# A change to a kernel

A Trainium2 kernel in raw Bass. Each change is traced through the code before it is run; then its result is given, and at the end why.

## The inputs

From the reference program:

~~~python
D_MODEL = 1024
BATCH = 1
SEQ = 1024
DEPTH = 2
GRID_W = 64
CTX_LEN = 256
HEAD_DIM = 64
EPS = 1e-6
A_HEADS = 8
A_KV_HEADS = 2
A_GROUP = A_HEADS // A_KV_HEADS
A_Q = A_HEADS * HEAD_DIM
A_KV = A_KV_HEADS * HEAD_DIM
A_IN = A_Q + 2 * A_KV
Q_BLOCK = 128
ROPE_THETA = 10000.0
ROPE_FREQS = HEAD_DIM // 4
B_GROUPS = 8
B_CH = 64
B_WIDTH = B_GROUPS * B_CH
CHUNK = 128
C_HEADS = 8
C_W = C_HEADS * HEAD_DIM
NA_MAX_ROWS = 8
NA_COLS = 16
D_CH = 512
CONV_W = 31
MIX_WIDTH = A_Q + B_WIDTH
EVEN_IN = A_IN + 2 * B_WIDTH
ODD_IN = 3 * C_W + 2 * D_CH
N_EVEN = (DEPTH + 1) // 2
N_ODD = DEPTH // 2
N_EXPERTS = 16
N_GROUPS = 4
EXPERTS_PER_GROUP = N_EXPERTS // N_GROUPS
TOPK_GROUPS = 1
TOP_K = 2
D_EXPERT = 512
MOE_BLOCK = 256
kernel_name = 'hybrid_flow_backbone'
~~~

The reference program's inputs, by name, type and shape:

~~~text
x: float32 [1, 1024, 1024]
c: float32 [1, 1024]
ctx: float32 [1, 256, 1024]
c_ctx: float32 [1024]
router_w: float32 [1024, 16]
router_b: float32 [16]
ada_w: float32 [2, 1024, 6144]
ada_b: float32 [2, 6144]
norm1_g: float32 [2, 1024]
norm2_g: float32 [2, 1024]
ev_w_in: float32 [1, 1024, 1792]
ev_w_out: float32 [1, 1024, 1024]
a_q_norm: float32 [1, 64]
a_k_norm: float32 [1, 64]
b_v_norm: float32 [1, 512]
b_ws: float32 [1, 8, 128, 128]
b_bs: float32 [1, 8, 128]
od_w_in: float32 [1, 1024, 2560]
od_w_out: float32 [1, 1024, 1024]
c_q_norm: float32 [1, 64]
c_k_norm: float32 [1, 64]
c_rpb: float32 [1, 8, 15, 31]
d_dw: float32 [1, 31, 512]
d_dw_b: float32 [1, 512]
d_ln_g: float32 [1, 512]
d_ln_b: float32 [1, 512]
moe_w_gate: float32 [2, 16, 1024, 512]
moe_w_up: float32 [2, 16, 1024, 512]
moe_w_down: float32 [2, 16, 512, 1024]
~~~

## The kernel

This version passes the check below. Parts that the changes do not touch are left out, as marked.

~~~python
from contextlib import ExitStack
import numpy as np
import concourse.bass as bass
from concourse import mybir
F32 = mybir.dt.float32
F32R = mybir.dt.float32r
I32 = mybir.dt.int32
ALU = mybir.AluOpType
ACT = mybir.ActivationFunctionType
AX = mybir.AxisListType
P = 128
D = 1024
KD = D // P
SEQ, CTX = 1024, 256
LT, CT = SEQ // P, CTX // P
NT = LT + CT
HD = 64
GRID_W = 64
# ... lines 19 to 21 left out
BW = 512
# ... lines 23 to 36 left out
def bc(ap, dim, n):
    v = ap.unsqueeze(dim)
    shape = list(v.shape)
    shape[dim] = n
# ... lines 41 to 48 left out
class Phase:
    def __init__(self, nc, name):
        self.nc, self.name, self.ctx, self.sems = nc, name, ExitStack(), []
    def __enter__(self):
        self.ctx.__enter__()
        return self
    def __exit__(self, *a):
        if self.sems:
            self.nc.clear_and_free_semaphores(self.sems)
            self.nc.all_engine_barrier()
        return self.ctx.__exit__(*a)
    def sb(self, name, shape, dt=F32):
        return self.ctx.enter_context(self.nc.sbuf_tensor(f"{self.name}_{name}", shape, dt))
    def alias(self, name, other, shape, dt=F32):
        at = self.nc.lookup_mloc(other).addr
        return self.nc.alloc_sbuf_tensor_at(f"{self.name}_{name}", shape, dt, offset=at)
    def ps(self, name, shape, dt=F32):
        return self.ctx.enter_context(self.nc.psum_tensor(f"{self.name}_{name}", shape, dt))
    def sem(self, name):
        self.sems.append(self.nc.alloc_semaphore(f"{self.name}_{name}"))
        return self.sems[-1]
def as_f32(ap):
    return ap.bitcast(F32)
class ModulationPart:
    COLS = 2 * D
    def __init__(self, ph, k, l, ada_w, ada_b, ring, sets=(0, 1, 2)):
        nc = ph.nc
        self.sets, self.units = sets, len(sets) * KD
        self.nc, self.k, self.l, self.ada_w, self.ada_b, self.RING = nc, k, l, ada_w, ada_b, ring
        self.w = [ph.sb(f"mod_w{i}", [P, self.COLS]) for i in range(ring)]
        self.bias = ph.sb("mod_bias", [P, len(sets), 512])
        self.row = ph.sb("mod_row", [P, len(sets), 512])
        self.acc = [ph.ps(f"mod_acc{s}", [P, 512]) for s in sets]
        self.b_in = ph.sem("mod_b_in")
        self.w_in = [ph.sem(f"mod_w_in{i}") for i in range(ring)]
        self.w_used, self.row_ready, self.stored = ph.sem("mod_w_used"), ph.sem("mod_row_ready"), ph.sem("mod_stored")
# ... lines 85 to 91 left out
    def load(self, eng, a=0, b=None):
# ... lines 93 to 120 left out
def modulation(nc, k, c, c_ctx, ada_w, ada_b, weights):
    with Phase(nc, "mod") as ph:
        part = ModulationPart(ph, k, 0, ada_w, ada_b, 4)
# ... lines 124 to 160 left out
class NormStage:
    def __init__(self, ph, k, l, tiles, src_of, two_streams):
        nc = ph.nc
        self.nc, self.k, self.l, self.tiles, self.src_of = nc, k, l, tiles, src_of
        self.n = len(tiles)
        self.nv = 2 if two_streams else 1
        self.x = [ph.sb(f"x{p}", [P, D]) for p in range(2)]
        self.junk = ph.sb("junk", [P, D], mybir.dt.bfloat16)
        self.ss = ph.sb("ss", [P, 2])
        self.ms = ph.sb("ms", [P, 2])
        self.rstd = ph.sb("rstd", [P, 2])
        self.hf = ph.sb("hf", [P, KD, P])
        self.hi = [ph.sb(f"hi{p}", [P, KD, P], F32R) for p in range(2)]
        self.lo = [ph.sb(f"lo{p}", [P, KD, P], F32R) for p in range(2)]
        self.cols = ph.sb("cols", [P, 3, self.nv, KD])
        self.gain = ph.sb("gain", [P, KD])
        self.col_rows = ph.sb("col_rows", [(2 * self.nv + 1) * KD, P])
        self.pt = [ph.ps(f"pt{h}", [P, 4, P]) for h in range(2)]
        s = ph.sem
        self.x_in = [s("x_in0"), s("x_in1")]
        self.cols_in, self.cols_turned, self.cols_copied, self.cols_ready = s("cols_in"), s("cols_turned"), s("cols_copied"), s("cols_ready")
        self.sq_done, self.ms_done, self.rstd_done, self.xn_done = s("sq_done"), s("ms_done"), s("rstd_done"), s("xn_done")
        self.pt_full, self.hf_ready, self.hi_done, self.lo_done = s("pt_full"), s("hf_ready"), s("hi_done"), s("lo_done")
        self.tile_used = None
    def load_columns(self, sp):
        k, l = self.k, self.l
        for v in range(self.nv):
            for j, what in enumerate((SH1, SC1)):
                at = (2 * v + j) * KD
# ... lines 190 to 264 left out
    def product(self, out, i, w_hi, w_lo, cols):
        a, b = cols
        hi, lo = self.hi[i % 2], self.lo[i % 2]
# ... lines 268 to 272 left out
    def first_products(self, pe, w, outs):
        hi, lo = self.hi[0], self.lo[0]
# ... lines 275 to 282 left out
class CombinedNorm(NormStage):
    def __init__(self, ph, k, l, tiles, src_of):
        NormStage.__init__(self, ph, k, l, tiles, src_of, True)
        self.gate = ph.sb("gate", [P, D])
        self.y = [[ph.sb(f"y{j}{p}", [P, D]) for p in range(2)] for j in range(2)]
        s = ph.sem
        self.gate_in, self.summed, self.gated = s("gate_in"), s("summed"), s("gated")
        self.weighed, self.mixed = s("weighed"), s("mixed")
        self.y_in = [[s(f"y_in{j}{p}") for p in range(2)] for j in range(2)]
        self.stored = [s(f"stored{p}") for p in range(2)]
    def load_gate(self, sp, v):
        if v:
            sp.wait_ge(self.gated, LT)
        sp.dma_start(self.gate[:, :], self.k.mod_d[0, v, G2 * D:(G2 + 1) * D].partition_broadcast(P)).then_inc(self.gate_in, 16)
    def gather(self, pool, i):
        p = i % 2
        if i >= 2:
            pool.wait_ge(self.xn_done, i - 1)
            pool.wait_ge(self.stored[p], 16 * (i // 2))
# ... lines 302 to 318 left out
    def store(self, sp, i):
        sp.wait_ge(self.summed, i + 1)
        sp.dma_start(self.k.x_d[i * P:(i + 1) * P, :], self.y[1][i % 2][:, :]).then_inc(self.stored[i % 2], 16)
# ... lines 322 to 327 left out
        self.nc.scalar.activation(self.junk[:, :], self.y[1][i % 2][:, :], ACT.Square,
                                  accum_out=self.ss[:, i % 2:i % 2 + 1]).then_inc(self.sq_done, 1)
    def scale(self, dve, i):
        dve.wait_ge(self.rstd_done, i + 1)
        self.nc.vector.tensor_scalar(self.x[i % 2][:, :], self.y[1][i % 2][:, :], self.rstd[:, i % 2:i % 2 + 1], None,
                                     ALU.mult).then_inc(self.xn_done, 1)
class SplitWeights:
    def __init__(self, ph, name, chunks, cols, src_of, raw=None, ring=2):
        self.RAW = ring
        self.nc, self.cols, self.src_of = ph.nc, cols, src_of
        self.half = cols // 2
        self.pieces = [(c, h) for c in range(chunks) for h in range(2)]
        self.hi = ph.sb(f"{name}_hi", [P, chunks, cols], F32R)
        self.lo = ph.sb(f"{name}_lo", [P, chunks, cols], F32R)
        self.raw = raw or [ph.sb(f"{name}_raw{i}", [P, self.half]) for i in range(self.RAW)]
        self.raw_in = [ph.sem(f"{name}_raw_in{i}") for i in range(self.RAW)]
        self.hi_done, self.lo_done = ph.sem(f"{name}_hi_done"), ph.sem(f"{name}_lo_done")
    def load(self, sp, a=0, b=None):
        for i, (c, h) in list(enumerate(self.pieces))[a:b]:
            if i >= self.RAW:
                sp.wait_ge(self.lo_done, i - self.RAW + 1)
            sp.dma_start(self.raw[i % self.RAW][:, :], self.src_of(c)[:, h * self.half:(h + 1) * self.half]
                         ).then_inc(self.raw_in[i % self.RAW], 16)
    def round_hi(self, act, a=0, b=None):
        for i, (c, h) in list(enumerate(self.pieces))[a:b]:
            act.wait_ge(self.raw_in[i % self.RAW], 16 * (i // self.RAW + 1))
            self.nc.scalar.activation(self.hi[:, c, h * self.half:(h + 1) * self.half], self.raw[i % self.RAW][:, :],
                                      ACT.Copy).then_inc(self.hi_done, 1)
    def rest_lo(self, dve, a=0, b=None):
        for i, (c, h) in list(enumerate(self.pieces))[a:b]:
            s = slice(h * self.half, (h + 1) * self.half)
            dve.wait_ge(self.hi_done, i + 1)
            self.nc.vector.tensor_tensor(self.lo[:, c, s], self.raw[i % self.RAW][:, :], as_f32(self.hi[:, c, s]),
                                         ALU.subtract).then_inc(self.lo_done, 1)
    def wait_all(self, pe):
        pe.wait_ge(self.lo_done, len(self.pieces))
def even_weights(ph, w_in):
    return SplitWeights(ph, "w", KD, A_IN + 2 * BW, lambda i: w_in[i * P:(i + 1) * P, :], ring=2)
def project_even(nc, k, w, q_norm, k_norm, v_norm, ws, bs, rope):
    with Phase(nc, "pe") as ph:
# ... lines 368 to 397 left out
        S = {x: ph.sem(x) for x in (
            "small_in bs_in rope_ready ws_ready gemm_q gemm_kv gemm_u gemm_v sq_q stat_q rqk_done qn_done v_copied "
            "r1_done r2_done q_ready k_ready q_out0 q_out1 kT_full kT_hi kT_done u_done vz_done sqv_done statv_done rv_done "
            "vn_done mix_full m_ready m_out0 m_out1 chain_v chain_p").split()}
# ... lines 402 to 404 left out
        with nc.Block() as block:
# ... lines 406 to 501 left out
            def _(dve):
# ... lines 503 to 506 left out
                for g in range(2):
                    dve.wait_ge(S["ws_ready"], g + 1)
                    src = (ps_q, ps_u)[g]
# ... lines 510 to 513 left out
                for i in range(NT + 1):
# ... lines 515 to 556 left out
                    if i:
# ... lines 558 to 567 left out
                        nc.vector.tensor_tensor(k.k0_both[HD:P, :, bass.ts(j, P)],
                                                ps_kT[HD:P, 0:2 * P].rearrange("p (g t) -> p g t", g=2),
                                                as_f32(kT_hi[HD:P, :, :]), ALU.subtract).then_inc(S["kT_done"], 1)
# ... lines 571 to 577 left out
            def _(pe):
# ... lines 579 to 602 left out
                for j in range(NT):
# ... lines 604 to 606 left out
                    if j == 0:
                        ns.transposes(pe, 1)
                        ns.first_products(pe, w, ((ps_q[:, :], (0, 512), S["gemm_q"]), (ps_kv[:, 0:256], (512, 768), S["gemm_kv"]),
                                                  (ps_u[:, :], (768, 1280), S["gemm_u"]), (ps_v[:, :], (1280, 1792), S["gemm_v"])))
                        continue
                    ns.product(ps_q[:, :], j, w.hi, w.lo, (0, 512)).then_inc(S["gemm_q"], 1)
# ... lines 613 to 616 left out
                    ns.product(ps_kv[:, 0:256], j, w.hi, w.lo, (512, 768)).then_inc(S["gemm_kv"], 1)
# ... lines 618 to 620 left out
                    ns.product(ps_u[:, :], j, w.hi, w.lo, (768, 1280)).then_inc(S["gemm_u"], 1)
                    if j:
                        pe.wait_ge(S["vz_done"], j)
                    ns.product(ps_v[:, :], j, w.hi, w.lo, (1280, 1792)).then_inc(S["gemm_v"], 1)
                finish(NT - 1)
def conv_weights(ph, w_in, o):
# ... lines 627 to 632 stand in the diff
    def __init__(self, ph, w_in):
        self.w_in = w_in
        self.w_qk = SplitWeights(ph, "w_qk", KD, 2 * BW, lambda i: w_in[i * P:(i + 1) * P, 0:2 * BW])
        self.yT = ph.sb("yT", [P, self.CC, SEQ + 2 * HALO])
        self.taps = ph.sb("taps", [P, self.CC, CONV])
        self.cols = ph.sb("cols", [P, 3, self.CC])
def project_tiles(nc, k, w, o, dw, dw_b, ln_g, ln_b):
    CC = o.CC
    with Phase(nc, "pc") as ph:
        tiles = list(range(NT))
# ... lines 643 to 647 left out
        S = {x: ph.sem('conv_' + x) for x in (
            "taps_in taps_full taps_ready cols_in zero_ready gemm_a gemm_g sg_done y_ready yT_full yT_done").split()}
        h_out = [ph.sem(f"h_out{p}") for p in range(2)]
        ns.tile_used = S["gemm_g"]
        with nc.Block() as block:
            @block.sync
            def _(sp):
# ... lines 655 to 658 left out
                o.w_qk.load(sp, 0, 2)
                ns.store(sp, 0)
                for i in range(NT):
# ... lines 662 to 666 left out
                    for n, src in enumerate((ns.hi, ns.lo)):
                        sp.dma_start(k.hT_d[i, n], as_f32(src[i % 2][:, :, :])).then_inc(h_out[i % 2], 16)
# ... lines 669 to 677 left out
                for p in range(2):
                    sp.wait_ge(ns.stored[p], 16 * NT // 2)
# ... lines 680 to 763 left out
            def _(pe):
# ... lines 765 to 782 left out
                for j in range(1, LT):
# ... lines 784 to 786 left out
                    ns.product(ps_g[:, :], j, w.hi, w.lo, (BW, 2 * BW)).then_inc(S["gemm_a"], 1)
                    transpose_y(j - 1)
                    ns.product(ps_a[:, :], j, w.hi, w.lo, (0, BW)).then_inc(S["gemm_g"], 1)
                transpose_y(LT - 1)
                ns.transposes(pe, NT - 1)
def project_heads(nc, k, w, o, q_norm, k_norm):
    H = BW // HD
    QT, CC = o.QT, o.CC
    NQ = SEQ // QT
    DIAG = {2: 6, 3: 5, 4: 5, 5: 5, 6: 5, 7: 5}
    with Phase(nc, "po") as ph:
        w_v = o.w_in[:, 2 * BW:3 * BW]
        wv_hi, wv_lo = w.hi[:, :, 0:BW], w.lo[:, :, 0:BW]
        wv_raw = [ph.sb(f"wv_raw{i}", [P, BW]) for i in range(2)]
        h_hi, h_lo = ([w.hi[:, :, BW + 2 * P * s + P * n:BW + 2 * P * s + P * (n + 1)] for s in range(2)] for n in range(2))
        acc = ph.alias("acc", w.lo, [P, KD, 2 * BW])[:, :, BW:2 * BW]
# ... lines 803 to 812 left out
        ps_q, ps_k, ps_v, ps_kT, ps_qT = (ph.ps(f"ps_{x}", [P, BW]) for x in ("q", "k", "v", "kT", "qT"))
        ps_c, ps_mu, ps_var = (ph.ps(f"ps_{x}", [P, QT]) for x in ("c", "mu", "var"))
        mu_bank, var_bank = (ps_mu, ps_c), (ps_var, ps_q)
        S = {x: ph.sem('head_' + x) for x in (
# ... lines 817 to 822 stand in the diff
            return 16 * (5 * min(j, LT) + 3 * max(j - LT, 0))
        def first(j):
            return 0 if j < LT else BW
        def per_head(ap):
            return ap.rearrange("p (h d) -> p h d", d=HD)
        def part(q):
            return acc.rearrange("p (c q) t -> p q c t", q=NQ)[:, q]
        with nc.Block() as block:
            @block.sync
            def _(sp):
                def load(j):
                    if j >= 2:
                        sp.wait_ge(S["gemm_v"], j - 1)
                    for n, dst in enumerate((h_hi, h_lo)):
                        sp.dma_start(as_f32(dst[j % 2]), k.hT_d[j, n]).then_inc(h_in[j % 2], 16)
                def store(j):
                    t = slice(j * P, (j + 1) * P)
                    sp.wait_ge(S["kT_done"], j + 1)
                    sp.wait_ge(S["v_copied"], j + 1)
                    parts = [(k.kh_d, k_hi), (k.kl_d, k_lo)]
                    if j < LT:
                        sp.wait_ge(S["qT_done"], j + 1)
                        parts += [(k.qh_d, q_hi), (k.ql_d, q_lo)]
                    for dst, src in parts:
                        sp.dma_start(dst[:, t].rearrange("(c p) t -> p c t", p=P), as_f32(src[:, :, :])).then_inc(S["head_out"], 16)
                    sp.dma_start(k.v_d[t, :], v[:, :]).then_inc(S["head_out"], 16)
                load(0)
                for n, src in enumerate((q_norm, k_norm)):
                    sp.dma_start(gains[:, n, :], src.partition_broadcast(P)).then_inc(S["gains_in"], 16)
# ... lines 852 to 854 left out
                    sp.dma_start(wv_raw[c % 2][:, :], w_v[c * P:(c + 1) * P, :]).then_inc(wv_in[c % 2], 16)
                    if c == 1:
                        load(1)
                for j in range(NT):
# ... lines 859 to 869 stand in the diff
                    act.wait_ge(S["prod_full"], 1)
                    nc.scalar.activation(acc[:, q, :], ps_c[:, :], ACT.Identity, bias=o.cols[:, 0, 0:1]).then_inc(S["prod_done"], 1)
                def square(q):
                    act.wait_ge(S["centred"], q + 1)
                    if q:
                        act.wait_ge(S["var_full"], q)
                    nc.scalar.activation(csq[:, :, :], part(q), ACT.Square).then_inc(S["squared"], 1)
# ... lines 877 to 879 left out
                def silu(q):
                    act.wait_ge(S["normed"], q + 1)
                    for c in range(CC):
                        nc.scalar.activation(acc[:, 2 * c + q, :], acc[:, 2 * c + q, :], ACT.Silu, bias=o.cols[:, 2, c:c + 1],
                                             scale=o.cols[:, 1, c:c + 1]).then_inc(S["silu_done"], 1)
# ... lines 885 to 888 left out
                for j in range(NT):
# ... lines 890 to 893 left out
                    if j < LT:
                        act.wait_ge(S["gemm_q"], j + 1)
                        nc.scalar.activation(sq[:, 0:BW], ps_q[:, :], ACT.Square).then_inc(S["sq_done"], 1)
                    act.wait_ge(S["gemm_k"], j + 1)
# ... lines 898 to 904 left out
                    if j:
                        act.wait_ge(S["head_out"], stored(j))
# ... lines 907 to 918 left out
            def _(pool):
                nc.gpsimd.memset(mean_w[:, :], 1.0 / BW).then_inc(S["consts"], 1)
                nc.gpsimd.memset(eps[:, :], EPS).then_inc(S["consts"], 1)
                for c in range(KD):
                    pool.wait_ge(S["wv_hi"], c + 1)
                    nc.gpsimd.tensor_tensor(wv_lo[:, c, :], wv_raw[c % 2][:, :], as_f32(wv_hi[:, c, :]), ALU.subtract).then_inc(S["wv_lo"], 1)
# ... lines 925 to 937 left out
            def _(dve):
                steps = [(t, c) for t in range(CONV) for c in range(CC)]
                done = [0]
                def convolve(n):
                    for t, c in steps[done[0]:done[0] + n]:
                        n = NQ if c else 1
                        dst, src = acc[:, 2 * c:2 * c + n, :], o.yT[:, c, t:t + n * QT].rearrange("p (q t) -> p q t", q=n)
# ... lines 945 to 1003 left out
            def _(pe):
# ... lines 1005 to 1015 left out
                def product(out, j, w_hi, w_lo, a, by_chunk=False):
                    hi, lo = h_hi[j % 2], h_lo[j % 2]
# ... lines 1018 to 1070 left out
class EvenPlan:
    def __init__(self):
        self.tiles = [0, 1, 2, LT, 3, 4, 5, LT + 1, 6, 7]
        self.steps, self.first, self.last = [], {}, {}
        for i, tile in enumerate(self.tiles):
            for g in range(2):
                self.first[i, g] = len(self.steps)
                self.steps += [(i, g, kt) for kt in self.key_tiles(i)]
                self.last[i, g] = len(self.steps) - 1
        self.events, self.banks, self.drains = [], {}, {}
        self.next_bank, self.uses = 0, [0, 0, 0]
        nt = len(self.tiles)
        for what in self.prepare(0):
            self.event(*what)
        for u in range(2):
            self.event('scores', u)
        for i in range(nt):
            a, b = self.first[i, 0], self.last[i, 1] + 1
            side = self.side_work(i)
            for u in range(a, b):
                for what in [x for at, x in side if self.step_of(at, x, b - a) == u - a]:
                    self.event(*what)
                if u + 2 < len(self.steps):
                    self.event('scores', u + 2)
                self.event('values', u)
                if u in (self.last[i, 0], self.last[i, 1]):
                    self.event('drain', i, self.steps[u][1])
        for _, what in self.finish(nt - 1):
            self.event(*what)
# ... lines 1100 to 1136 left out
class BiasRows:
    PART = 4
    NP = GRID_W // PART
    def __init__(self, rpbs, skews):
        self.rpbs, self.skews = rpbs, skews
    def place(self, ph, k):
        self.nc, self.k = ph.nc, k
        self.bias = [ph.sb(f"bias_rows{i}", [8 * 15, P]) for i in range(2)]
        self.skew = [ph.sb(f"skew{i}", [8 * 15, self.PART, P]) for i in range(2)]
        self.rows = [ph.sb(f"rows{i}", [8 * 15, self.PART, P]) for i in range(2)]
        self.zeroed, self.bias_in, self.made = ph.sem("rows_zeroed"), ph.sem("rows_bias_in"), ph.sem("rows_made")
        self.copied = ph.sem("rows_copied")
        self.skew_in = [ph.sem(f"rows_skew_in{p}") for p in range(2)]
        self.out = [ph.sem(f"rows_out{p}") for p in range(2)]
    def load_skew(self, pool, n):
        i, part = divmod(n, self.NP)
# ... lines 1153 to 1163 left out
    def mask(self, pool, n):
        i, part = divmod(n, self.NP)
# ... lines 1166 to 1177 left out
    def tables(self, o):
        out, k = [], self.k
        for h in range(8):
            for half in range(2):
                s = slice(half * GRID_W, (half + 1) * GRID_W)
                for dst, r0, n in ((k.inner_d[o, h, s, :], (3, 4)[o], 8), (k.edge_d[o, h, s, 0, :], (5, 1)[o] - half, 10),
                                   (k.edge_d[o, h, s, 1, :], (1, 5)[o] - half, 10)):
                    src = bass.AP(k.rows_d.tensor, ((o * 8 + h) * 15 + r0) * GRID_W * P + P // 2 - 1,
                                  [[P - 1, GRID_W], [GRID_W * P, n], [1, GRID_W]])
                    out.append((dst.rearrange("p (s c) -> p s c", s=n), src))
        return out
    def copy(self, eng, n):
# ... lines 1190 to 1193 left out
        dst, src = self.tables(o)[m]
# ... lines 1195 to 1197 left out
def attend_even(nc, k, w_out, bias_rows):
# ... lines 1199 to 1201 left out
    with Phase(nc, "at0") as ph:
# ... lines 1203 to 1229 left out
        S = {n: ph.sem(n) for n in (
            "q_in m_in x_in rows_in rows_ready rw_in rw_hi_done rw_ready ones_ready copied scored exp_done valued drained q_hi q_lo max_done "
            "nmx_zero nmx_done shifted summed aT_ready a_hi a_lo m_hi g_full tmp_ready x_added x_stored sq_done ms_done rstd_done "
            "n_scaled h_ready h_stored h_hi router_full router_copied router_turned router_done zero_ready zeroed").split()}
# ... lines 1234 to 1248 left out
        with nc.Block() as block:
            @block.sync
            def _(sp):
# ... lines 1252 to 1266 left out
                for n, (c, half) in enumerate(w.pieces):
                    if n >= w.RAW:
                        sp.wait_ge(w.lo_done, n - w.RAW + 1)
                    dst, src = w.raw[n % w.RAW], w_rows(c)
# ... lines 1271 to 1396 left out
            def _(dve):
                def split_w(a, b):
                    for n in range(a, b):
                        c, half = w.pieces[n]
                        cols = slice(half * 512, (half + 1) * 512)
# ... lines 1402 to 1406 left out
                for ev in plan.events:
# ... lines 1408 to 1424 left out
                    elif what == 'max':
                        n, pieces = ev[2], plan.max_pieces(i)
                        heads, c, _, size = pieces[n]
# ... lines 1428 to 1430 left out
                        src = ps[:, :, :].rearrange("p c t -> p (c t)")[:, 0:len(heads) * size]
# ... lines 1432 to 1490 left out
            def _(pe):
# ... lines 1492 to 1502 left out
                for ev in plan.events:
# ... lines 1504 to 1511 left out
                    elif what == 'max':
                        heads, _, a, size = plan.max_pieces(i)[ev[2]]
# ... lines 1514 to 1557 left out
                    elif what == 'out':
# ... lines 1559 to 1567 left out
                        cols = slice(half * 512, (half + 1) * 512)
# ... lines 1569 to 1576 left out
                    elif what == 'router':
# ... lines 1578 to 1582 left out
                        split_product(ps_g[0:NE, 0:P], rw_hi, rw_lo, hT_hi, hT_lo, slice(0, P)).then_inc(S["router_full"], 1)
# ... lines 1584 to 1586 left out
class OddPlan:
    def __init__(self):
        self.units = [(h, g) for h in range(8) for g in range(2)]
        self.steps, self.first, self.last = [], {}, {}
        for u, (h, g) in enumerate(self.units):
            self.first[u] = len(self.steps)
            local = self.local(g)
            self.steps += [(u, LT, 0, 4)] + local[:3] + [(u, LT + 1, 0, 4)] + local[3:]
            self.steps[self.first[u]:] = [(u, *s[1:]) for s in self.steps[self.first[u]:]]
            self.last[u] = len(self.steps) - 1
        self.events, self.banks = [], {}
        self.next_bank, self.uses = 0, [0, 0]
        self.added, n = {}, 0
        for s, (u, kt, c0, c1) in enumerate(self.steps):
            if kt < LT:
                n += 1
            self.added[s] = n
        for j in range(4):
            self.event('max', 0, j)
        self.event('shift', 0)
        for s in range(2):
            self.event('scores', s)
        nu = len(self.units)
        for u in range(nu):
            for s in range(self.first[u], self.last[u] + 1):
                at = s - self.first[u]
                for j in [j for j, turn in enumerate((0, 0, 1, 2)) if u + 1 < nu and turn == at]:
                    self.event('max', u + 1, j)
                if u and self.units[u - 1][0] % 2:
                    if 2 <= at < 6:
                        self.event('invert', u - 1, at - 2)
                    if at == 6:
                        self.event('normal', u - 1)
                if u + 1 < nu and at == 4:
                    self.event('shift', u + 1)
                if s % 4 == 3 and s // 4 < 16:
                    self.event('weights', s // 4)
                if s + 2 < len(self.steps):
                    self.event('scores', s + 2)
                self.event('values', s)
            self.event('drain', u)
        for c in range(4):
            self.event('invert', nu - 1, c)
        self.event('normal', nu - 1)
# ... lines 1631 to 1633 left out
    def table(self, g, kt, c0):
        t0 = 2 * (4 * g + c0 - kt)
        if kt in ((2, 3), (4, 5))[g]:
            return 'edge', t0 + (6, 2)[g]
        return 'inner', t0 + 4
    def event(self, what, *a):
        if what in ('max', 'shift'):
            b = self.next_bank
            self.banks[(what, *a)] = (b, self.uses[b])
# ... lines 1643 to 1659 stand in the diff
        mx = [ph.sb(f"mx{g}", [P, 4, 2]) for g in range(2)]
        nmx = ph.sb("nmx", [P, 4 + P])
        sums, total = ph.sb("sums", [P, 2, 512]), ph.sb("total", [P, 2, 512])
        a = ph.sb("a", [P, 512])
# ... lines 1664 to 1666 left out
        S = {n: ph.sem(n) for n in ("filled filled_pool nmx_done shifted scored added exp_done valued drained inverted a_ready a_hi a_lo").split()}
        bias_in, qk_in, rest_in = ([ph.sem(f"{n}{p}") for p in range(2)] for n in ("bias_in", "qk_in", "rest_in"))
# ... lines 1669 to 1671 left out
            b, n = plan.banks[(what, *x)]
            eng.wait_ge(t_full[b], n + 1)
            return ps_t[b], t_read[b]
        def emptied(eng, what, *x):
# ... lines 1676 to 1711 stand in the diff
                    act.dma_start(vo[h][:, :, h, :], k.v_d.rearrange("(t p) (h d) -> h p t d", p=P, d=HD)[h]).then_inc(rest_in[h], 16)
                for ev in plan.events:
                    what, i = ev[0], ev[1]
                    if what == 'scores':
# ... lines 1716 to 1719 left out
                        if kt < LT:
                            act.wait_ge(S["added"], plan.added[s])
                            src = sb[(plan.added[s] - 1) % 2]
                        else:
                            act.wait_ge(S["scored"], s + 1)
                            src = ps_s[s % 2]
                        nc.scalar.activation(pT[s % 3][:, 0:n], src[:, 0:n], ACT.Exp).then_inc(S["exp_done"], 1)
                    elif what == 'shift':
                        h, g = units[i]
                        ps, read = full(act, *ev)
                        nc.scalar.activation(qr[h % 2][HD:HD + 1, g * 512:(g + 1) * 512], ps[0:1, 0:512], ACT.Copy).then_inc(read, 1)
                    elif what == 'weights':
                        w.round_hi(act, i, i + 1)
                    elif what == 'drain':
# ... lines 1734 to 1740 left out
                        if g == 1 and h + 2 < 8:
                            act.dma_start(vo[h % 2][:, :, h % 2, :], k.v_d.rearrange("(t p) (h d) -> h p t d", p=P, d=HD)[h + 2]
                                          ).then_inc(rest_in[h % 2], 16)
                    elif what == 'normal':
                        h, g = units[i]
                        act.wait_ge(S["a_ready"], h // 2 * 2 + g + 1)
                        nc.scalar.activation(k.a_hi[:, h // 2, g * 512:(g + 1) * 512], a[:, :], ACT.Copy).then_inc(S["a_hi"], 1)
            @block.gpsimd
            def _(pool):
                def load_w(n):
                    c, half = w.pieces[n]
                    pool.dma_start(w.raw[n % w.RAW][:, :], w.src_of(c)[:, half * w.half:(half + 1) * w.half]).then_inc(w.raw_in[n % w.RAW], 16)
# ... lines 1753 to 1756 left out
                for ev in plan.events:
                    what, i = ev[0], ev[1]
                    if what == 'weights':
                        c, half = w.pieces[i]
                        cols = slice(half * w.half, (half + 1) * w.half)
# ... lines 1762 to 1767 left out
                    elif what == 'normal':
# ... lines 1769 to 1771 left out
                        if n > 1:
                            pool.wait_ge(S["a_lo"], n - 1)
                            pool.wait_ge(S["a_hi"], n - 1)
                        nc.gpsimd.tensor_tensor(a[:, :], total[:, g, :], sums[:, g, :], ALU.mult).then_inc(S["a_ready"], 1)
                        pool.wait_ge(S["a_hi"], n)
                        c = slice(g * 512, (g + 1) * 512)
                        nc.gpsimd.tensor_tensor(k.a_lo[:, h // 2, c], a[:, :], as_f32(k.a_hi[:, h // 2, c]), ALU.subtract).then_inc(S["a_lo"], 1)
            @block.vector
            def _(dve):
                for p in range(2):
                    nc.vector.memset(as_f32(k1[p][HD:HD + 1, :]), 1.0).then_inc(S["filled"], 1)
# ... lines 1783 to 1899 left out
def output_odd(nc, k, w):
    tiles = range(LT)
    with Phase(nc, "ou1") as ph:
# ... lines 1903 to 1916 left out
        S = {n: ph.sem(n) for n in (
            "rows_in rows_ready rw_in rw_hi_done rw_ready m_hi m_lo g_full tmp_ready x_added sq_done ms_done rstd_done n_scaled h_ready "
            "h_full h_hi h_lo router_full router_copied router_turned router_done").split()}
        m_in, x_in, x_out, h_out = ([ph.sem(f"{n}{p}") for p in range(2)] for n in ("m_in", "x_in", "x_out", "h_out"))
        with nc.Block() as block:
# ... lines 1922 to 1994 left out
            def _(dve):
# ... lines 1996 to 2010 left out
                for i in tiles:
# ... lines 2012 to 2025 left out
                    nc.vector.tensor_scalar(ms[:, p:p + 1], ss[:, p:p + 1], 1.0 / D, EPS, ALU.mult, ALU.add).then_inc(S["ms_done"], 1)
# ... lines 2027 to 2036 left out
            def _(pe):
# ... lines 2038 to 2060 left out
                for i in tiles:
                    p, t = i % 2, slice(i * P, (i + 1) * P)
                    for half in range(2):
                        cols = slice(half * 512, (half + 1) * 512)
                        if i >= 2:
                            pe.wait_ge(S["tmp_ready"], 2 * (i - 2) + half + 1)
                        for c in range(KD):
                            if c == 4:
                                pe.wait_ge(S["m_lo"], i + 1)
                            hi, lo = (k.a_hi[:, c, t], k.a_lo[:, c, t]) if c < 4 else (m_hi[p][:, c - 4, :], m_lo[p][:, c - 4, :])
                            for n, (l, r) in enumerate(((hi, w.hi), (hi, w.lo), (lo, w.hi))):
                                mm = nc.tensor.matmul(ps_g[p][half][:, :], l, r[:, c, cols], start=(c == 0 and n == 0),
# ... lines 2073 to 2079 left out
                        scores(i - 1)
                route(LT - 1)
                turn(LT - 2)
                scores(LT - 1)
# ... lines 2084 to 2089 stand in the diff
        raw = RawWeights(ph, t['moe_w_gate'][l], t['moe_w_up'][l], t['moe_w_down'][l])
        route(nc, k, l, nt, raw, t['k_lower'], t['k_count'], t['k_token'], t['ada_w'], t['ada_b'])
        experts(nc, k, l, raw, nt)
class RawWeights:
    def __init__(self, ph, w_gate, w_up, w_down):
        self.gate, self.up, self.down = w_gate, w_up, w_down
        self.gu = [ph.sb(f"gu{p}", [P, KD, 2 * F]) for p in range(2)]
        self.d = ph.sb("d", [P, KF, D])
        self.gu_in, self.d_in = [ph.sem(f"gu_in{p}") for p in range(2)], ph.sem("d_in")
# ... lines 2099 to 2105 left out
def route(nc, k, l, nt, raw, lower, count, token, ada_w, ada_b):
    with Phase(nc, f"ro{l}") as ph:
        aff, sel = ph.sb("aff", [P, nt, NE]), ph.sb("sel", [P, nt, NE])
        bias = ph.sb("bias", [P, NE])
        low = ph.sb("low", [P, P])
# ... lines 2111 to 2121 left out
        before = ph.sb("before", [P, nt, NE])
# ... lines 2123 to 2127 left out
        dest = ph.sb("dest", [P, 2, nt])
        ps_before, ps_total = ph.ps("ps_before", [P, nt * NE]), ph.ps("ps_total", [P, nt * NE])
        consts_in, bias_in, aff_done, chain_v = ph.sem("consts_in"), ph.sem("bias_in"), ph.sem("aff_done"), ph.sem("chain_v")
# ... lines 2131 to 2133 left out
        part = ModulationPart(ph, k, 1, ada_w, ada_b, 12) if l == 0 else None
        with nc.Block() as block:
            @block.sync
            def _(sp):
                sp.dma_start(bias[:, :], k.router_b.partition_broadcast(P)).then_inc(consts_in, 16)
                sp.dma_start(low[:, :], lower).then_inc(consts_in, 16)
# ... lines 2140 to 2248 left out
def experts(nc, k, l, raw, nt):
    most = max_blocks(nt)
    with Phase(nc, f"ex{l}") as ph:
# ... lines 2252 to 2255 left out
        at, nil = (ph.sb(x, [P, 1], I32) for x in ("at", "nil"))
# ... lines 2257 to 2265 left out
        S = {n: ph.sem(n) for n in "slots_in slots_float slots_full slots_ready at_ready x_in g_full gu_full silu_done h_ready h_full h_hi h_lo x_hi gu_hi_done gu_ready d_hi_done d_ready y_out".split()}
# ... lines 2267 to 2286 left out
        def per_block(eng, e, turn):
            count, first = block_range(eng, e)
# ... lines 2289 to 2560 left out
def constants():
# ... lines 2562 to 2573 left out
    for query, key in ((col, col + x - (P // 2 - 1)), (col + x - (P // 2 - 1), col)):
        first = np.clip(query - 8, 0, GRID_W - 16)
# ... lines 2576 to 2581 left out
def build(nc, t, out, stop=None):
    k = Kit()
    k.norm1_g, k.norm2_g, k.router_w, k.router_b = t['norm1_g'], t['norm2_g'], t['router_w'], t['router_b']
    def dram(name, shape, dt=F32):
# ... lines 2586 to 2595 left out
    k.kh_d, k.kl_d = dram("kh_d", [BW, NT * P]), dram("kl_d", [BW, NT * P])
    k.qh_d, k.ql_d = dram("qh_d", [BW, SEQ]), dram("ql_d", [BW, SEQ])
# ... lines 2598 to 2600 left out
    k.edge_d, k.inner_d = dram("edge_d", [2, 8, P, 2, 10 * GRID_W]), dram("inner_d", [2, 8, P, 8 * GRID_W])
# ... lines 2602 to 2607 left out
    with ExitStack() as ctx:
# ... lines 2609 to 2621 left out
        with ExitStack() as keep:
            k.k0_both = keep.enter_context(nc.sbuf_tensor("k0_both", [P, 2, NT * P], F32R))
            k.v0 = keep.enter_context(nc.sbuf_tensor("v0", [P, NT, A_KV], F32))
            with Phase(nc, "pw") as ph:
# ... lines 2626 to 2634 left out
        if stop == 'at0':
            return k
        with ExitStack() as keep:
            moe(nc, k, keep, 0, t, NT)
            if stop == 'moe0':
                return k
            with Phase(nc, "cv") as shared:
                o = OddShared(shared, t['od_w_in'][0])
                with Phase(nc, "cw") as ph:
                    w = conv_weights(ph, t['od_w_in'][0], o)
                    project_tiles(nc, k, w, o, t['d_dw'][0], t['d_dw_b'][0], t['d_ln_g'][0], t['d_ln_b'][0])
# ... lines 2646 to 2655 stand in the diff
        with ExitStack() as keep:
            moe(nc, k, keep, 1, t, LT)
            combine(nc, k, 1, LT)
    return k
def kernel(**inputs):
    import concourse.bacc as bacc
    from concourse.bass_utils import run_bass_kernel_spmd
    nc = bacc.Bacc("TRN2", target_bir_lowering=False, num_devices=1)
    arrays, t = {}, {}
    back = {'k_rpb_back': np.ascontiguousarray(np.asarray(inputs['c_rpb'])[:, :, ::-1, ::-1])}
    for name, a in [(n, np.ascontiguousarray(inputs[n])) for n in _INS] + list(constants().items()) + list(back.items()):
        arrays[f"in_{name}"] = a
        t[name] = nc.dram_tensor(f"in_{name}", a.shape, mybir.dt.from_np(a.dtype), kind="ExternalInput").ap()
    out = nc.dram_tensor("out_0", (1, SEQ, D), F32, kind="ExternalOutput").ap()
# ... lines 2670 to 2672 left out
~~~

## The check

Each version is built for the chip and then run in the instruction-level simulator with its race detector on. The run must end, and the outputs must be finite and agree with the reference within bounds. A version can fail by a data race, a semaphore race, a deadlock, NaN or inf, wrong values, a read of memory that it has not written, or a refusal by the build. The simulator fills memory that was never written with NaN and refuses most reads of bytes that still belong to an earlier tile. The race detector takes semaphore waits and drains, with what follows from them, as order. Queue order serves between TensorE's matmuls and transposes, except in the row-tile case below; on another engine it does not order a compute instruction's write after an earlier compute instruction's read, whatever the distance. It also counts as data races, when nothing orders them, two engines on one PSUM bank and 32-partition quadrant, reads included; two matmuls from different row tiles of one tiling mode into one bank and quadrant; and two Pool instructions in which different Q7 cores both read or both write the same 16 partitions, the cores being counted from each operand's start partition. A wait on an engine's compute instruction covers its earlier compute instructions. Most reads of SBUF or PSUM bytes last written under another tensor's name are refused, padding included.

## Change 1, to the kernel above

~~~diff
--- before.py
+++ after.py
@@ -627,6 +627,51 @@
     raw = ph.alias("raw", o.w_qk.lo, [P, 8, BW])
     return SplitWeights(ph, "w", KD, 2 * BW, lambda i: w_in[i * P:(i + 1) * P, 3 * BW:5 * BW],
                         raw=[raw[:, i, :] for i in range(8)], ring=8)
+class HeadBuffers:
+    SHAPES = (("kb", [P, NT * P], F32R), ("qb", [P, SEQ], F32R), ("edge", [P, 2, 10 * GRID_W], F32),
+              ("inner", [P, 10 * GRID_W + CT * P], F32), ("qr", [P, SEQ], F32R), ("k1", [P, NT * P], F32R),
+              ("edgeT", [P, 2, 10 * GRID_W], F32), ("innerT", [P, 10 * GRID_W], F32))
+    LOADS = 12
+    def __init__(self, place):
+        for name, shape, dt in self.SHAPES:
+            t = place(name, shape, dt)
+            if name == "kb":
+                self.kb = t
+            elif name == "qb":
+                self.qb = t
+            elif name == "edge":
+                self.edge = t
+            elif name == "inner":
+                self.inner = t
+            elif name == "qr":
+                self.qr = t
+            elif name == "k1":
+                self.k1 = t
+            elif name == "edgeT":
+                self.edgeT = t
+            else:
+                self.innerT = t
+    def load_qk(self, sp, k, h, sem):
+        r = slice(h * HD, (h + 1) * HD)
+        for dst, src in ((self.qb[0:HD, :], k.qh_d), (self.qb[HD:P, :], k.qh_d), (self.kb[0:HD, :], k.kh_d), (self.kb[HD:P, :], k.kl_d)):
+            sp.dma_start(as_f32(dst), src[r, :]).then_inc(sem, 16)
+    def load_rest(self, sp, k, h, sem):
+        r = slice(h * HD, (h + 1) * HD)
+        sp.dma_start(as_f32(self.qr[0:HD, :]), k.ql_d[r, :]).then_inc(sem, 16)
+        sp.dma_start(as_f32(self.k1[0:HD, :]), k.kh_d[r, :]).then_inc(sem, 16)
+    def load_tables(self, sp, k, h, o, sem):
+        inner, edge = ((self.inner, self.edge), (self.innerT, self.edgeT))[o]
+        for half in range(2):
+            s, a = slice(half * GRID_W, (half + 1) * GRID_W), (o + half) * GRID_W
+            sp.dma_start(inner[s, a:a + 8 * GRID_W], k.inner_d[o, h, s, :]).then_inc(sem, 16)
+        sp.dma_start(edge[:, :, :], k.edge_d[o, h]).then_inc(sem, 16)
+def overlay(nc, name, at):
+    where = [at]
+    def place(part, shape, dt):
+        t = nc.alloc_sbuf_tensor_at(f"{name}_{part}", shape, dt, offset=where[0])
+        where[0] += 4 * int(np.prod(shape[1:]))
+        return t
+    return place
 class OddShared:
     QT = 4 * P
     CC = BW // P
@@ -817,6 +862,8 @@
             "gains_in gemm_q gemm_k gemm_v sq_done sums_done stat_done r_done qk_done q_ready k_ready v_copied kT_full kT_hi kT_done "
             "qT_full qT_hi qT_done head_out wv_hi wv_lo consts diag_ready conv_done prod_full prod_done mu_full centred squared "
             "var_full var_ready root_done normed silu_done stored").split()}
+        head = HeadBuffers(overlay(nc, "po_head", k.low))
+        head_in = ph.sem("head_in")
         h_in = [ph.sem(f"h_in{p}") for p in range(2)]
         wv_in = [ph.sem(f"wv_in{p}") for p in range(2)]
         def stored(j):
@@ -859,11 +906,18 @@
                     if j + 2 < NT:
                         load(j + 2)
                     store(j)
+                sp.wait_ge(S["gemm_q"], LT)
+                sp.wait_ge(S["gemm_k"], NT)
+                sp.wait_ge(S["head_out"], stored(NT))
+                head.load_qk(sp, k, 0, head_in)
+                head.load_tables(sp, k, 0, 0, head_in)
+                head.load_rest(sp, k, 0, head_in)
+                head.load_tables(sp, k, 0, 1, head_in)
                 for q in range(NQ):
                     sp.wait_ge(S["silu_done"], CC * (q + 1))
                     sp.dma_start(k.mT_d.rearrange("(c p) t -> p c t", p=P)[:, :, q * QT:(q + 1) * QT], part(q)).then_inc(S["stored"], 16)
                 sp.wait_ge(S["stored"], 16 * NQ)
-                sp.wait_ge(S["head_out"], stored(NT))
+                sp.wait_ge(head_in, 16 * head.LOADS)
             @block.scalar
             def _(act):
                 def take(q):
@@ -1643,17 +1697,15 @@
             self.uses[b] += 1
             self.next_bank = 1 - b
         self.events.append((what, *a))
-def attend_odd(nc, k, w):
+def attend_odd(nc, k, w, first):
     plan = OddPlan()
     units, steps = plan.units, plan.steps
     with Phase(nc, "at1") as ph:
-        kb, k1 = ([ph.sb(f"{n}{p}", [P, NT * P], F32R) for p in range(2)] for n in ("kb", "k1"))
-        qb, qr = ([ph.sb(f"{n}{p}", [P, SEQ], F32R) for p in range(2)] for n in ("qb", "qr"))
+        heads = [first, HeadBuffers(ph.sb)]
+        kb, k1, qb, qr = [x.kb for x in heads], [x.k1 for x in heads], [x.qb for x in heads], [x.qr for x in heads]
+        edge, edgeT = [x.edge for x in heads], [x.edgeT for x in heads]
+        inner, innerT = [x.inner for x in heads], [x.innerT for x in heads]
         vo = [ph.sb(f"vo{p}", [P, NT, 2, HD]) for p in range(2)]
-        edge = [ph.sb(f"edge{p}", [P, 2, 10 * GRID_W]) for p in range(2)]
-        edgeT = [ph.sb(f"edgeT{p}", [P, 2, 10 * GRID_W]) for p in range(2)]
-        inner = [ph.sb(f"inner{p}", [P, 10 * GRID_W + CT * P]) for p in range(2)]
-        innerT = [ph.sb(f"innerT{p}", [P, 10 * GRID_W]) for p in range(2)]
         sb = [ph.sb(f"sb{i}", [P, 512]) for i in range(2)]
         pT = [ph.sb(f"pT{i}", [P, 512]) for i in range(3)]
         junk = [ph.sb(f"junk{i}", [P, 10 * GRID_W + CT * P]) for i in range(2)]
@@ -1676,36 +1728,29 @@
             b, n = plan.banks[(what, *x)]
             eng.wait_ge(t_read[b], n + 1)
         def bias_ready(eng, h):
-            eng.wait_ge(bias_in[h % 2], 16 * 3 * (h // 2 + 1))
+            if h:
+                eng.wait_ge(bias_in[h % 2], 16 * 3 * (h // 2 + h % 2))
         def qk_ready(eng, h):
-            eng.wait_ge(qk_in[h % 2], 16 * 4 * (h // 2 + 1))
+            if h:
+                eng.wait_ge(qk_in[h % 2], 16 * 4 * (h // 2 + h % 2))
         def rest_ready(eng, h):
-            eng.wait_ge(rest_in[h % 2], 16 * 6 * (h // 2 + 1))
+            eng.wait_ge(rest_in[h % 2], 16 * (6 * (h // 2) + (6 if h % 2 else 1)))
         with nc.Block() as block:
             @block.sync
             def _(sp):
-                def tables(h, o, edges, inners, first, sem):
-                    p = h % 2
-                    for half in range(2):
-                        s, a = slice(half * GRID_W, (half + 1) * GRID_W), (first + half) * GRID_W
-                        sp.dma_start(inners[p][s, a:a + 8 * GRID_W], k.inner_d[o, h, s, :]).then_inc(sem[p], 16)
-                    sp.dma_start(edges[p][:, :, :], k.edge_d[o, h]).then_inc(sem[p], 16)
-                for h in range(8):
-                    p = h % 2
+                for h in range(1, 8):
+                    p, b = h % 2, heads[h % 2]
                     if h >= 2:
                         sp.wait_ge(S["nmx_done"], 2 * (h - 2) + 2)
-                        tables(h, 0, edge, inner, 0, bias_in)
+                        b.load_tables(sp, k, h, 0, bias_in[p])
                         sp.wait_ge(S["scored"], plan.last[2 * (h - 2) + 1] + 1)
-                    r = slice(h * HD, (h + 1) * HD)
-                    for dst, src in ((qb[p][0:HD, :], k.qh_d), (qb[p][HD:P, :], k.qh_d), (kb[p][0:HD, :], k.kh_d), (kb[p][HD:P, :], k.kl_d)):
-                        sp.dma_start(as_f32(dst), src[r, :]).then_inc(qk_in[p], 16)
+                    b.load_qk(sp, k, h, qk_in[p])
                     if h < 2:
-                        tables(h, 0, edge, inner, 0, bias_in)
-                    sp.dma_start(as_f32(qr[p][0:HD, :]), k.ql_d[r, :]).then_inc(rest_in[p], 16)
-                    sp.dma_start(as_f32(k1[p][0:HD, :]), k.kh_d[r, :]).then_inc(rest_in[p], 16)
+                        b.load_tables(sp, k, h, 0, bias_in[p])
+                    b.load_rest(sp, k, h, rest_in[p])
                     if h >= 2:
                         sp.wait_ge(S["added"], plan.added[plan.last[2 * (h - 2) + 1]])
-                    tables(h, 1, edgeT, innerT, 1, rest_in)
+                    b.load_tables(sp, k, h, 1, rest_in[p])
             @block.scalar
             def _(act):
                 for h in range(2):
@@ -2084,6 +2129,8 @@
                 turn(LT - 1)
 def moe(nc, k, keep, l, t, nt):
     k.dest = keep.enter_context(nc.sbuf_tensor(f"dest{l}", [P, 2, NT], I32))
+    if l == 0:
+        k.low = nc.lookup_mloc(k.dest).addr
     k.weight = keep.enter_context(nc.sbuf_tensor(f"weight{l}", [P, 2, NT], F32))
     k.blocks = keep.enter_context(nc.sbuf_tensor(f"blocks{l}", [P, 3, NE], I32))
     with Phase(nc, f"mw{l}") as ph:
@@ -2646,10 +2693,12 @@
                     project_heads(nc, k, w, o, t['c_q_norm'][0], t['c_k_norm'][0])
         if stop == 'po':
             return k
-        with Phase(nc, "ow") as ph:
+        with Phase(nc, "hd") as low, Phase(nc, "ow") as ph:
+            heads = HeadBuffers(low.sb)
+            assert nc.lookup_mloc(heads.kb).addr == k.low
             w = SplitWeights(ph, "w", KD, D, lambda i: t['od_w_out'][0][i * P:(i + 1) * P, :])
             k.a_hi, k.a_lo = (ph.sb(n, [P, 4, SEQ], F32R) for n in ("a_hi", "a_lo"))
-            attend_odd(nc, k, w)
+            attend_odd(nc, k, w, heads)
             output_odd(nc, k, w)
         if stop == 'at1':
             return k
~~~

### Trace

1. The diff, in order.
   - New class `HeadBuffers` holds eight SBUF tensors, with helpers `load_qk` (4 DMAs), `load_rest` (2) and `load_tables` (3).
   - New `overlay` places such tensors with `alloc_sbuf_tensor_at`.
   - `project_heads` gains `head` at `k.low`, semaphore `head_in`, three waits on SP, twelve DMAs and a final wait; the `head_out` wait moves up.
   - `attend_odd` takes `first`; set 0 becomes `first` and set 1 comes from `ph.sb`.
   - The thresholds of `bias_in`, `qk_in` and `rest_in` change, and SP loads heads 1 to 7.
   - `moe` records `k.low`.
   - `build` opens phase `hd`, makes `heads`, asserts one address and passes `heads` on.

2. Sizes per partition: kb 1280*4 = 5120, qb 4096, edge 2*640*4 = 5120, inner (640+256)*4 = 3584, qr 4096, k1 5120, edgeT 5120, innerT 2560. The sum is 34816 bytes. `overlay` steps by `4 * prod(shape[1:])`, and each size is a multiple of 32 bytes. In phase `hd` the same `SHAPES` order is used, so the later tensors should sit at the same offsets once kb does.

3. Does the overlay hit live data in `po`? `k.low` is the address of dest0. From there come dest0 (80 bytes), weight0 (80) and blocks0 (192), then phase `cv`, whose first tensors are `w_qk_hi` (8*1024*4 = 32768) and `w_qk_lo` (32768). The end at 34816 lies in w_qk_hi or early in w_qk_lo, even with some padding of the small tensors. It does not reach `w_qk_raw`, `yT`, `taps` or `cols`. The conv weights, with `acc` aliased on their lo part, belong to the later phase `cw`.

4. Who reads w_qk last? The q and k products on PE do. SP waits `gemm_q` >= 8 and `gemm_k` >= 10, the last counts for LT = 8 and NT = 10. A wait on an engine's compute instruction covers its earlier compute instructions, so all PE reads of w_qk are behind it. ACT and DVE writes of w_qk belong to `project_tiles`, whose phase ends in a barrier, so they are ordered too. dest0 and its neighbours serve the gather of the earlier phase, which ends in a barrier. No overwrite race shows in the printed lines.

5. Are the DRAM sources complete? `stored(10)` = 16*(5*8+3*2) = 736, the total of `head_out`. SP waits for it before reading `qh_d`, `kh_d`, `kl_d` and `ql_d`. Each DMA has fully landed at that count. `inner_d` and `edge_d` are written in earlier phases by `BiasRows.copy`; the lines that wait for those copies are left out.

6. Could SP hang on these waits? The head_out stores were issued before the wait, and neither PE's last products nor the stores need the conv stores that now follow. ACT's conv work waits on `head_out` and on PE and DVE counts, not on `head_in`. Nothing waits in a circle. `LOADS` = 4+3+2+3 = 12, so the last wait is 192, reached exactly. The phase exit clears the semaphore after that.

7. Thresholds in `attend_odd`, in units of 16.
   - `qk_in[0]`: head 0 needs no wait; head 2 waits 4*(1+0) = 4 and SP has added 4. Head 6 waits 12. `qk_in[1]`: head 1 waits 4, head 7 waits 16.
   - `bias_in[0]`: head 2 waits 3; `bias_in[1]`: head 1 waits 3, head 3 waits 6.
   - `rest_in[0]`: head 0 waits 1, the vo load of ACT. Head 2 waits 7 = 1 + 5 + 1. Head 6 waits 19 = 1 + 3*6. `rest_in[1]`: head 1 waits 6, head 3 waits 12.
   
   All counts match the DMAs.

8. Can a head 2 load meet head 0's wait of 1 on `rest_in[0]` instead of the vo load? SP issues `load_rest` for head 2 only after `scored` reaches the last step of unit 1. PE's values for earlier steps need vo, but the lines placing `rest_ready` are left out. With the score buffers being reused, the head 0 consumers have to be past their first waits by then. No fault can be shown here.

9. Do the fills clobber preloaded head 0 data? The printed memset writes `k1[p][HD:HD+1]`, while the load writes `k1[0:HD]`. The other fills are left out. The old SP stream loaded heads 0 and 1 with no wait on `filled`, so any fill overlapping a table load would already have been an unordered pair of writes; the printed regions are disjoint as well.

10. Address and space: `hd` opens outside the `keep` that held dest0, at the level where that `keep` began. The allocator should return the same base, and the `assert` tests it. SBUF use in `attend_odd` is unchanged in sum, with one set simply moved below `w`. The operands keep their shapes and dtypes, and DMAs use `as_f32` views with matching types.

11. Who writes the bytes of `heads.kb` before head 0 reads them, and under which name? In `project_heads` the tensors come from `overlay(nc, "po_head", k.low)`, so the DMAs write `po_head_kb`, `po_head_qb`, `po_head_inner` and so on. In `build`, `HeadBuffers(low.sb)` makes separate tensors named `hd_kb`, `hd_qb`, `hd_inner` at those addresses. The `assert` proves equal addresses only. Nothing copies or rewrites: SP now runs `for h in range(1, 8)`, and the first write of set 0's qb and kb under the `hd` names is `load_qk` for head 2, which waits for `scored` past unit 1.

12. Head 0 is consumed before that. The plan opens with `max` for unit 0, whose PE products read `kb[0]` and `qb[0]`, meaning `hd_kb` and `hd_qb`. `qk_ready(eng, 0)` now waits for nothing. The bytes hold valid values from `po`, but were last written under `po_head_kb` and `po_head_qb`. The check refuses most reads of bytes last written under another tensor's name. The existing aliases differ: `raw` over w_qk.lo, and `acc` over w.lo, are each written and read through the alias.

13. Ranking: ordering, counts, DRAM sources and addresses all hold as far as the printed lines show. The head 0 read of `hd_kb`/`hd_qb` comes on every schedule, at the very start of `attend_odd`, with no write under those names before it. The forecast is a refused read of memory that holds another tensor's data, at the first `max` product of unit 0.

Verdict before the run: it reads memory that it has not written, or goes out of bounds (chance of passing: 6 in 100).

### Result

The version read memory that it had not written, or went out of bounds.

~~~text
RuntimeError: Attempt to read data for sbuf tensor hd_qb (id: 226) accessed memory that's potentially conflicting with
  - po_head_qb_12301 (line 671, 
~~~

## Trying a fix

Steps 11 and 12 found this: the message's reader `hd_qb` (id 226) is set 0's `qb`, and `po_head_qb_12301` is its preload's name; the rest is cut. Head 0 has to be read through the overlay's own handles, with `hd` kept to reserve their bytes.

~~~diff
--- before.py
+++ after.py
@@ -863,5 +863,5 @@
             "qT_full qT_hi qT_done head_out wv_hi wv_lo consts diag_ready conv_done prod_full prod_done mu_full centred squared "
             "var_full var_ready root_done normed silu_done stored").split()}
-        head = HeadBuffers(overlay(nc, "po_head", k.low))
+        head = k.head = HeadBuffers(overlay(nc, "po_head", k.low))
         head_in = ph.sem("head_in")
         h_in = [ph.sem(f"h_in{p}") for p in range(2)]
@@ -2699,5 +2699,5 @@
             w = SplitWeights(ph, "w", KD, D, lambda i: t['od_w_out'][0][i * P:(i + 1) * P, :])
             k.a_hi, k.a_lo = (ph.sb(n, [P, 4, SEQ], F32R) for n in ("a_hi", "a_lo"))
-            attend_odd(nc, k, w, heads)
+            attend_odd(nc, k, w, k.head)
             output_odd(nc, k, w)
         if stop == 'at1':
~~~

All eight tensors of set 0 now keep one name from the preload through head 6, and the `hd` tensors still hold the 34816 bytes back from other tensors. Counts and space do not change. The remaining risk is a fault hidden behind the early stop: an unordered fill or load in left-out lines, or a `gemm_q` wait that misses a use of `w_qk`. The printed waits make this unlikely. Chance of passing: 84 in 100.

The patched version passed the check.

The run confirms that head 0 may be read through the overlay's handles, under the simulator; the patched version was not run on a chip. The transfers and waits are those of the failing version, and so are the addresses if all eight offsets match, as the equal order and sizes in `SHAPES` suggest. On that footing the patch only quiets the ownership check, and it gives up nothing of the change. The eight `hd` tensors now only reserve space. The `assert` still compares one address, so it does not test that they cover the whole overlay.

## Why change 1 failed

The rule comes from the check's text: most reads of bytes last written under another tensor's name are refused. Before the change, SP in `attend_odd` loaded heads 0 and 1 itself, so set 0 was written and read under one name.

Only the checker objects, by the code: SP waits for `16 * head.LOADS` = 192, and the Trainium skill's page "DMA: Bandwidth & Descriptors" takes the full count as landed data. For the failing version this assumes that all eight offsets match; no chip was run.

The trace in hindsight. Steps 11 and 12 decided it, and they hold. The recount gives 34816 bytes, `stored(10)` = 736, 12 loads or 192, and thresholds 4, 7, 12, 16 and 19 in units of 16.

Several closures rested on left-out lines: the `inner_d` and `edge_d` copies in step 5, the ACT and DVE writes of w_qk in step 4, the absence of a cycle in step 6, the place of `rest_ready` in step 8, and the other fills in step 9. The first run got as far as the `hd_qb` read, so the address `assert` of step 10 held. The patched version keeps the changed thresholds and the head 0 preload, and its pass settles these doubts for the simulator.

To carry over. When a change places two tensors on the same SBUF bytes, check that every read goes through the name under which its bytes were last written. An assert on equal addresses does not satisfy this checker.
